# A change to a kernel

A Trainium2 kernel in raw Bass. Each change is traced through the code before it is run; then its result is given, and at the end why.

## The inputs

From the reference program:

~~~python
D_MODEL = 1024
BATCH = 1
SEQ = 1024
DEPTH = 2
CHUNK = 64
N_META = 16
DA_HEADS = 4
DA_HEAD_DIM = 64
DA_QK_W = DA_HEADS * 2 * DA_HEAD_DIM
DA_V_W = DA_HEADS * 2 * DA_HEAD_DIM
SW_HEADS = 8
SW_KV_HEADS = 2
SW_GROUP = SW_HEADS // SW_KV_HEADS
SW_HEAD_DIM = 64
SW_Q_W = SW_HEADS * SW_HEAD_DIM
SW_KV_W = SW_KV_HEADS * SW_HEAD_DIM
WINDOW = 128
WIN_CHUNKS = WINDOW // CHUNK
N_BUCKETS = 32
MAX_DISTANCE = 128
N_BIAS_HEADS = DA_HEADS + SW_HEADS
D_FF = ((8 * D_MODEL // 3 + 255) // 256) * 256
OFF_AK = DA_QK_W
OFF_AV = 2 * DA_QK_W
OFF_BQ = OFF_AV + DA_V_W
OFF_BK = OFF_BQ + SW_Q_W
OFF_BV = OFF_BK + SW_KV_W
OFF_GA = OFF_BV + SW_KV_W
OFF_GB = OFF_GA + D_MODEL
D_IN = OFF_GB + D_MODEL
ALPHA = (2 * DEPTH) ** 0.25
BETA = (8 * DEPTH) ** -0.25
LN_EPS = 1e-5
RMS_EPS = 1e-5
Q_BLOCK = 128
NEG_INF = -1e30
kernel_name = 'hybrid_diffattn_swa_sinks_streaming_encoder'
_drawn_inputs = setup_inputs
def setup_inputs(seed: int = 0) -> dict:
    key = jax.random.key(seed)
    ks = jax.random.split(key, 24)
    def nrm(k, shape, scale):
        return jax.random.normal(k, shape, jnp.float32) * scale
    return {
        'x': nrm(ks[0], (BATCH, SEQ, D_MODEL), 1.0),
        'meta_tokens': nrm(ks[1], (N_META, D_MODEL), 1.0),
        'ln_in_g': 1.0 + nrm(ks[2], (D_MODEL,), 0.05),
        'ln_in_b': nrm(ks[3], (D_MODEL,), 0.05),
        'rel_bias': nrm(ks[4], (N_BUCKETS, N_BIAS_HEADS), 0.5),
        'w_in': nrm(ks[5], (DEPTH, D_MODEL, D_IN), D_MODEL ** -0.5),
        'lambda_q1': nrm(ks[6], (DEPTH, DA_HEAD_DIM), 0.1),
        'lambda_k1': nrm(ks[7], (DEPTH, DA_HEAD_DIM), 0.1),
        'lambda_q2': nrm(ks[8], (DEPTH, DA_HEAD_DIM), 0.1),
        'lambda_k2': nrm(ks[9], (DEPTH, DA_HEAD_DIM), 0.1),
        'subln_g': 1.0 + nrm(ks[10], (DEPTH, 2 * DA_HEAD_DIM), 0.05),
        'sinks': nrm(ks[11], (DEPTH, SW_HEADS), 0.5),
        'w_proj_a': nrm(ks[12], (DEPTH, DA_V_W, D_MODEL), BETA * DA_V_W ** -0.5),
        'w_proj_b': nrm(ks[13], (DEPTH, SW_Q_W, D_MODEL), BETA * SW_Q_W ** -0.5),
        'w_out': nrm(ks[14], (DEPTH, D_MODEL, D_MODEL), BETA * D_MODEL ** -0.5),
        'ln1_g': 1.0 + nrm(ks[15], (DEPTH, D_MODEL), 0.05),
        'ln1_b': nrm(ks[16], (DEPTH, D_MODEL), 0.05),
        'w_ffn_in': nrm(ks[17], (DEPTH, D_MODEL, 2 * D_FF), D_MODEL ** -0.5),
        'w_ffn_out': nrm(ks[18], (DEPTH, D_FF, D_MODEL), BETA * D_FF ** -0.5),
        'ln2_g': 1.0 + nrm(ks[19], (DEPTH, D_MODEL), 0.05),
        'ln2_b': nrm(ks[20], (DEPTH, D_MODEL), 0.05),
    }
def setup_inputs(seed=0):
    import zlib
    import numpy as np
    out = dict(_drawn_inputs(seed))
    spreads = {}
    factors = {'meta_tokens': 2.742,
     'lambda_q1': 64.0,
     'lambda_k1': 8.0,
     'lambda_q2': 8.0,
     'lambda_k2': 8.0,
     'subln_g': 8.0,
     'sinks': 35.375}
    for name, (base, spread) in spreads.items():
        noise = np.random.default_rng([zlib.crc32(name.encode()), seed]).standard_normal(out[name].shape)
        drawn = base * np.exp(spread * noise) if base else spread * noise
        out[name] = __import__('jax').numpy.asarray(drawn.astype(out[name].dtype))
    for name, factor in factors.items():
        out[name] = (out[name] * factor).astype(out[name].dtype)
    return out
~~~

## The kernel

This version passes the check below. Parts that the changes do not touch are left out, as marked.

~~~python
import math
import numpy as np
import concourse.bass as bass
from concourse import mybir
F32 = mybir.dt.float32
F32R = mybir.dt.float32r
ALU = mybir.AluOpType
ACT = mybir.ActivationFunctionType
P = 128
DEPTH = 2
D = 1024
KT = D // P
META = 16
SEQ = 1024
TOK = META + SEQ
CHUNK = 64
DA_HEADS, SW_HEADS, SW_KV = 4, 8, 2
HD = 64
D_FF = 2816
FT = D_FF // P
FGROUPS = (8, 8, 6)
ALPHA = (2 * DEPTH) ** 0.25
LN_EPS = 1e-5
RMS_EPS = 1e-5
NEG = -1e30
N_BUCKETS, MAX_DISTANCE = 32, 128
N_BIAS = DA_HEADS + SW_HEADS
CH = [(0, 348), (348, 346), (694, 346)]
NCH = len(CH)
CW = 348
V_SLABS = 7
DA_SLABS = 8
SW_SLABS = 3
M_SLABS = 3 * KT
O_SLABS = KT
S_DA = V_SLABS
S_SW = S_DA + DA_SLABS
S_M = S_SW + SW_SLABS
S_O = S_M + M_SLABS
S_F = S_O + O_SLABS
SLABS = S_F + sum(2 * n + KT for n in FGROUPS)
TILES = 1 + SEQ // P
Q0 = [0] + [META + P * t for t in range(TILES - 1)]
NQ = [META] + [P] * (TILES - 1)
HEADS = DA_HEADS + SW_HEADS // SW_KV
BOFF = TOK - 1
BW = TOK + P
WOFF, WW = 2 * P + META, 3 * P + META
DCOL = TOK - P
SWD, SWF, SWD1, SWN, SWW = 64, 192, 208, 336, 352
SWP = 64
PC_LAM, PC_SUB, PC_SINK, PC_G1, PC_B1, PC_G2, PC_B2 = 0, 2, 3, 11, 19, 27, 35
NPAR = 43
class Lin:
    def __init__(self, c=0, t=()):
        self.c, self.t = c, tuple(t)
    def __add__(self, n):
        return Lin(self.c + n, self.t)
    def __mul__(self, n):
        return Lin(self.c * n, [(r, k * n) for r, k in self.t])
    def value(self):
        e = self.c
        for r, k in self.t:
            e = r * k + e
        return e
def at_least(n):
    return n.value() if isinstance(n, Lin) else n
def past(n):
    return at_least(n + 1)
class Groups:
    def __init__(self, n, beside):
        self.bank = [4 + i % 2 if i in beside else i % 6 for i in range(n)]
        self.total = [self.bank.count(b) for b in range(6)]
    def before(self, b, g):
        return self.bank[:g].count(b)
    def uses(self, L, b, g, per=0, reg=None):
        t = [(L, self.total[b])]
        if reg is not None:
            t.append((reg, self.before(b, g + per) - self.before(b, g)))
        return Lin(self.before(b, g), t)
    def at(self, L, g, per=0, reg=None):
        b = self.bank[g]
        assert reg is None or b == self.bank[g + per]
        count = Lin(g, [(L, len(self.bank))] + ([(reg, per)] if reg is not None else []))
        return count, b, self.uses(L, b, g, per, reg)
G_DA, G_M = 3 * S_DA, 3 * S_M
G_O = G_M + 12 * KT
G_F = G_O + 3 * O_SLABS
GR = Groups(3 * SLABS + 3 * KT, range(G_DA, G_M))
def is_da(hh):
    return hh < DA_HEADS
def p_cols(hh, i):
    if is_da(hh):
        return 0, Q0[i] + NQ[i]
    return (SWP + SWD, SWP + SWD + META) if i == 0 else (SWP + (SWD if i == 1 else 0), SWP + SWD1)
def blocks(hh, i):
    if is_da(hh):
        return [(0, META, 0, 0)] + [(META + P * j, P, 1 + j, 0) for j in range(i)]
    if i == 0:
        return [(SWP + SWD, META, 0, m) for m in range(2)]
    out = []
    for m in range(2):
        if i >= 2:
            out.append((0, P, i - 1, m))
        out += [(SWP + SWD, P, i, m), (SWP + SWF, META, 0, m)]
    return out
def batches(hh, i):
    return -(-len(blocks(hh, i)) // 4)
def runs(bl, b0):
    out = []
    for j in range(b0, min(b0 + 4, len(bl))):
        if out and out[-1][2] == bl[j][1]:
            out[-1][1] = j + 1
        else:
            out.append([j, j + 1, bl[j][1]])
    return out
TRB = [0]
# ... lines 118 to 120 left out
def term(reg, per):
    return [(reg, per)] if reg is not None else []
def slabn(L, s, per=0, reg=None):
    return Lin(s, [(L, SLABS)] + term(reg, per))
def tile(L, hh, i, reg=None):
    return Lin(TILES * hh + i, [(L, HEADS * TILES)] + term(reg, 2 * TILES))
def da_tile(L, hh, i, reg=None):
    return Lin(TILES * hh + i, [(L, DA_HEADS * TILES)] + term(reg, 2 * TILES))
def sw_tile(L, hh, i):
    return Lin(TILES * (hh - DA_HEADS) + i, [(L, (HEADS - DA_HEADS) * TILES)])
def trs(L, hh, i, reg=None):
    return Lin(TRB[TILES * hh + i], [(L, TRB[-1])] + term(reg, TRB[2 * TILES]))
def tpar(hh, i):
    return (TILES * hh + i) % 2
def steps(hhs):
    return [(hh, i) for hh in hhs for i in range(TILES)]
def fill(hh, i):
    if is_da(hh):
        return [divmod(i - 1, NCH)] if 1 <= i <= 6 else []
    return [(0, (i - 1) // 2)] if hh < HEADS - 1 and i in (1, 3, 5) else []
def fill_slab(hh):
    return S_DA + 2 * hh if is_da(hh) else S_SW + hh - DA_HEADS
def fill_group(L, hh, so, c, reg):
    return GR.at(L, 3 * (fill_slab(hh) + so) + c, 12 if reg is not None else 0, reg)
def ln_steps():
    return [(c if c < NCH else None, c - 1 if c else None) for c in range(NCH + 1)]
def bucket_onehot():
    half, exact = N_BUCKETS // 2, N_BUCKETS // 4
    d = np.arange(BW) - BOFF
    n = np.abs(d)
    large = exact + (np.log(np.maximum(n, 1).astype(np.float32) / np.float32(exact))
                     / np.float32(math.log(MAX_DISTANCE / exact)) * np.float32(half - exact)).astype(np.int32)
    b = np.where(d > 0, half, 0) + np.where(n < exact, n, np.minimum(large, half - 1))
    return (np.arange(N_BUCKETS)[:, None] == b[None, :]).astype(np.float32)
def build(nc, xT, wst, par, lnin, lamv, table, onehot, eye, outT):
    def sem(name):
        return nc.alloc_semaphore(name)
    top = [2176]
    def place(name, shape, dt=F32, at=None):
        o = top[0] if at is None else at
        end = o + -(-4 * int(np.prod(shape[1:])) // 32) * 32
        if at is None:
            top[0] = end
        return nc.alloc_sbuf_tensor_at(name, shape, dt, offset=o), end
# ... lines 165 to 171 left out
    pr, o = place("pr", [P, 2, 2, TOK], at=o)
    aT, o = place("aT", [P, 2, TILES, P], at=o)
    osb, o = place("osb", [P, P], at=o)
    junk, o = place("junk", [P, P], at=o)
# ... lines 176 to 185 left out
    T, _ = place("T", [P, 2, TOK])
# ... lines 187 to 191 left out
    parb, _ = place("parb", [P, DEPTH, NPAR])
    cur, _ = place("cur", [P, NPAR])
    lng, _ = place("lng", [P, 2 * KT])
    stat, _ = place("stat", [P, 2, 16])
# ... lines 196 to 198 left out
    SQ, STD, RSTD, HALF = 0, 4 * CW, 5 * CW, 3 * CW
    scb = [nc.alloc_psum_tensor(f"scores{m}", [P, 2 * 512], F32) for m in range(2)]
    bank = [scb[b // 2][:, 512 * (b % 2):512 * (b % 2) + 512] for b in range(4)]
    bank += [nc.alloc_psum_tensor(f"bank{i}", [P, 512], F32)[:, :] for i in range(4, 8)]
    TB, OB = bank[6], bank[7]
    brows = nc.dram_tensor("brows", [N_BIAS, BW], F32, kind="Internal").ap()
    drep = nc.dram_tensor("drep", [DA_HEADS, P, BW], F32, kind="Internal").ap()
    wrep = nc.dram_tensor("wrep", [SW_HEADS, P, WW], F32, kind="Internal").ap()
# ... lines 207 to 214 left out
    exp_ready, sink_exp, den_ready, recip_ready, coef_ready, half_ready, a_ready = (
        sem("exp_ready"), sem("sink_exp"), sem("den_ready"), sem("recip_ready"), sem("coef_ready"),
        sem("half_ready"), sem("a_ready"))
    tr_ready, tr_evac, av_ready, sq_o, ms_ready, rms_ready, o_ready, ot_ready, ot_evac = (
        sem("tr_ready"), sem("tr_evac"), sem("av_ready"), sem("sq_o"), sem("ms_ready"), sem("rms_ready"),
        sem("o_ready"), sem("ot_ready"), sem("ot_evac"))
    at_clear, pad_ready, cur_ready = sem("at_clear"), sem("pad_ready"), sem("cur_ready")
    ghi_ready, g_ready, merged = sem("ghi_ready"), sem("g_ready"), sem("merged")
# ... lines 223 to 233 left out
    BACC = 1 + NCH * KT
    MACC = 1 + NCH * (KT - 1)
# ... lines 236 to 238 left out
    def _(sp):
        for dst, src in ((ident, eye), (parb, par), (lng, lnin), (tab, table), (oh, onehot)):
            sp.dma_start(dst[:], src).then_inc(par_landed, 16)
        sp.dma_start(lamb[:], lamv.partition_broadcast(P)).then_inc(par_landed, 16)
        for c0, cw in CH:
# ... lines 244 to 254 left out
        with sp.Fori(0, DEPTH * SLABS // 2 - 1) as i:
            for j in range(2):
                sp.wait_ge(wlo_ready, at_least(Lin(1 + j, [(i, 2)])))
                sp.dma_start(wraw[:, j], wst[bass.ds(i * 2 + (2 + j), 1)].rearrange("a p k m -> p (a k) m")) \
                    .then_inc(raw_landed[j], 16)
        sp.wait_ge(wlo_ready, at_least(DEPTH * SLABS - 1))
# ... lines 261 to 265 left out
    def _(pe):
        X, G = (xhi, xlo), (ghi, glo)
        for primed in (group_ready, scores_ready, tr_ready, ot_ready):
            pe.sem_inc(primed, 1)
        def group(src, k0, nk, slot, c, g):
            _, b, uses = g
            c0, cw = CH[c]
            pe.wait_ge(bank_free[b], past(uses))
            hi, lo = src
            for k in range(k0, k0 + nk):
                for n, (w, x) in enumerate(((whi, hi), (whi, lo), (wlo, hi))):
                    mm = pe.matmul(bank[b][:, 0:cw], w[:, slot, k], x[:, k, c0:c0 + cw],
                                   start=(k == k0 and n == 0), stop=(k == k0 + nk - 1 and n == 2))
            mm.then_inc(group_ready, 1)
        def layer_norm(n):
            for c, d in ln_steps():
# ... lines 282 to 288 left out
                if d is not None:
                    c0, cw = CH[d]
                    pe.wait_ge(sqsum, at_least(n * 21 + 7 * (d + 1)))
                    if d:
                        pe.wait_ge(std_ready, at_least(n * 3 + d))
                    pe.matmul(TB[:, 0:cw], ones[:, :], acc[:, c0:c0 + cw], start=True, stop=True) \
                        .then_inc(var_ready, 1)
        def scores(L, hh, i, reg):
            q0, nq, qp = Q0[i], NQ[i], hh % 2
            t = tile(L, hh, i, reg)
            kp = qp if is_da(hh) else 0
            for m in range(2):
                rows = slice(HD * m, HD * m + HD)
                q = Q[rows, qp, q0:q0 + nq]
                if t.c or m:
                    pe.wait_ge(scores_used, past(t * 2 + (m - 1)))
                    if i == 0:
                        pe.sem_inc(pe_waits, 1)
                if is_da(hh):
                    for k0 in range(0, q0 + nq, 512):
                        kw = min(512, q0 + nq - k0)
                        if k0 < 1024:
                            dst = bank[2 * m + k0 // 512][0:nq, 0:kw]
                        else:
                            if m == 0:
                                pe.wait_ge(o_ready, past(t + (-1)))
                            else:
                                pe.wait_ge(scores_ready, past(t * 2 + 1))
                            dst = OB[0:nq, 256 + META * m:256 + META * m + kw]
                        mm = pe.matmul(dst, q, K[rows, kp, k0:k0 + kw], start=True, stop=True)
                elif i == 0:
                    mm = pe.matmul(bank[2 * m][0:nq, SWD:SWD + META], q, K[rows, kp, 0:META], start=True, stop=True)
                else:
                    prev = CHUNK if i >= 2 else 0
                    pe.matmul(bank[2 * m][:, SWD - prev:SWD + P], q, K[rows, kp, q0 - prev:q0 + P],
                              start=True, stop=True)
                    mm = pe.matmul(bank[2 * m][:, SWF:SWF + META], q, K[rows, kp, 0:META], start=True, stop=True)
                mm.then_inc(scores_ready, 1)
        def out_transpose(L, hh, i, reg):
            nq = NQ[i]
            pe.wait_ge(o_ready, past(tile(L, hh, i, reg) + 1))
            if i == 0:
                pe.sem_inc(pe_waits, 1)
            pe.transpose(TB[:, 0:nq], osb[0:nq, :], ident[0:nq, 0:nq]).then_inc(ot_ready, 1)
        def transposes(L, hh, i, reg):
            t, nq, par = tile(L, hh, i, reg), NQ[i], tpar(hh, i)
            bl, tr = blocks(hh, i), trs(L, hh, i, reg)
            pe.wait_ge(a_ready, at_least(t + 1))
            if not is_da(hh) and i >= 2:
                pe.wait_ge(pad_ready, at_least(Lin(1, [(L, 1)])))
            pe.wait_ge(ot_evac, past(t))
            if i == 0:
                pe.sem_inc(pe_waits, 1)
            for b0 in range(0, len(bl), 4):
                if b0:
                    pe.wait_ge(tr_evac, at_least(tr + b0 // 4))
                for j, (col, nk, _, m) in enumerate(bl[b0:b0 + 4]):
                    mm = pe.transpose(TB[0:nk, P * j:P * j + nq], pr[0:nq, par, m, col:col + nk],
                                      ident[0:nq, 0:nq])
                mm.then_inc(tr_ready, 1)
        def values(L, hh, i, reg):
            t, nq, par = tile(L, hh, i, reg), NQ[i], tpar(hh, i)
            bl = blocks(hh, i)
            pe.wait_ge(tr_evac, at_least(trs(L, hh, i, reg) + batches(hh, i)))
            pe.wait_ge(o_ready, past(t))
            pe.sem_inc(pe_waits, 1)
            if is_da(hh):
                if i == TILES - 2:
                    pe.wait_ge(scores_used, past(t * 2 + 4))
                    pe.sem_inc(pe_waits, 1)
                if i == 0:
                    pe.wait_ge(at_clear, at_least(Lin(1, [(L, 1)])))
                    pe.sem_inc(pe_waits, 1)
                for j, (_, nk, vt, _) in enumerate(bl):
                    v = V[0:nk, vt, bass.ds(reg * (2 * P) + P * hh, P)]
                    mm = pe.matmul(OB[:, 0:P], aT[0:nk, par, j, :], v, start=(j == 0), stop=(j == len(bl) - 1))
            else:
                per = len(bl) // 2
                for j, (_, nk, vt, m) in enumerate(bl):
                    mm = pe.matmul(OB[0:nq, HD * m:HD * m + HD], aT[0:nk, par, j, 0:nq],
                                   V[0:nk, vt, 4 * P + HD * m:4 * P + HD * m + HD],
                                   start=(j % per == 0), stop=(j % per == per - 1))
            mm.then_inc(av_ready, 1)
        def attention(L, hhs, reg):
            st = steps(hhs)
            for n in range(-1, len(st) + 1):
                if n + 1 < len(st):
                    hh, i = st[n + 1]
                    if i == 0:
                        for b in (4, 5):
                            pe.wait_ge(bank_free[b], past(GR.uses(L, b, 3 * fill_slab(hh), 12 if reg is not None else 0, reg)))
                            pe.sem_inc(pe_waits, 1)
                    scores(L, hh, i, reg)
                if 0 <= n < len(st):
                    hh, i = st[n]
                    for so, c in fill(hh, i):
                        s = fill_slab(hh) + so
                        if c == 0:
                            pe.wait_ge(wlo_ready, at_least(slabn(L, s, 4, reg) + 1))
                        group(X, 0, KT, s % 2, c, fill_group(L, hh, so, c, reg))
                if n >= 1:
                    out_transpose(L, *st[n - 1], reg)
                if 0 <= n < len(st):
                    transposes(L, *st[n], reg)
                    values(L, *st[n], reg)
        pe.wait_ge(par_landed, 96)
        for j, (c0, cw) in enumerate(((0, 512), (512, 512), (1024, BW - 1024))):
            mm = pe.matmul(bank[j][0:N_BIAS, 0:cw], tab[:, :], oh[:, c0:c0 + cw], start=True, stop=True)
        mm.then_inc(brow_psum, 1)
        pe.wait_ge(brow_ready, 1)
        pe.wait_ge(cst_ready, 3)
        layer_norm(Lin(0))
        with pe.Fori(0, DEPTH) as L:
            for s in range(V_SLABS):
                pe.wait_ge(wlo_ready, at_least(slabn(L, s) + 1))
                for c in range(NCH):
                    if s == 0:
                        pe.wait_ge(x_ready, at_least(Lin(8 * c + 8, [(L, 48)])))
                    group(X, 0, KT, s % 2, c, GR.at(L, 3 * s + c))
                if 1 <= s <= 5:
                    v = s - 1
                    for c in range(NCH):
                        _, b, uses = GR.at(L, 3 * v + c)
                        pe.wait_ge(bank_free[b], past(uses + 1))
                    for b in range(3):
                        if b != 1:
                            pe.wait_ge(vtr_used, past(Lin(3 * v + max(b - 1, 0), [(L, 15)])))
                        for j in range(4 * b, min(4 * b + 4, TILES)):
                            mm = pe.transpose(bank[6 + b % 2][0:NQ[j], P * (j - 4 * b):P * (j - 4 * b) + P],
                                              pr[:, 0, 0, Q0[j]:Q0[j] + NQ[j]], ident[:, :])
                        mm.then_inc(vtr_ready, 1)
            for b in range(4):
# ... lines 421 to 470 left out
    def _(act):
        def split_hi(sn, slot, rawn):
            act.wait_ge(raw_landed[slot], at_least(rawn))
            act.activation(whi[:, slot], wraw[:, slot], ACT.Copy).then_inc(whi_ready, 1)
        def next_hi(L, s, g, per=0, reg=None):
            act.wait_ge(group_ready, past(g[0]))
            split_hi(slabn(L, s + 1, per, reg), (s + 1) % 2,
                     Lin(16 * ((s + 1) // 2 + 1), [(L, 8 * SLABS)] + term(reg, 8 * per)))
        def evac(g, dst, c, func=ACT.Copy, scale=1.0):
            count, b, _ = g
            act.wait_ge(group_ready, past(count + 1))
            act.activation(dst, bank[b][:, 0:CH[c][1]], func, scale=scale).then_inc(bank_free[b], 1)
        def layer_norm(n, gb, k0):
            for c, d in ln_steps():
# ... lines 485 to 493 left out
                if d is not None:
                    c0, cw = CH[d]
                    act.wait_ge(var_ready, at_least(n * 3 + (d + 1)))
                    if d:
                        act.wait_ge(rstd_ready, at_least(n * 3 + d))
                    act.activation(scr[:, STD:STD + cw], TB[:, 0:cw], ACT.Sqrt, bias=cst[:, 1:2]) \
                        .then_inc(std_ready, 1)
                    for k in range(KT):
                        act.wait_ge(xn_ready, at_least(n * 24 + (8 * d + k + 1)))
                        act.activation(y[:, k, c0:c0 + cw], y[:, k, c0:c0 + cw], ACT.Identity,
                                       bias=gb[:, k0 + KT + k:k0 + KT + k + 1],
                                       scale=gb[:, k0 + k:k0 + k + 1]).then_inc(xf_ready, 1)
        def load_bias(buf, h):
            for p0, c0, c1 in ((0, 0, TOK - CHUNK), (CHUNK, TOK - CHUNK, TOK)):
                src = bass.AP(tensor=drep.tensor, offset=h * (P * BW) + (p0 * (BW - 1) + BOFF - DCOL + c0),
                              ap=[[BW - 1, P - p0], [1, c1 - c0]])
                act.dma_start(T[p0:P, buf, c0:c1], src).then_inc(bias_landed[buf], 16)
        def load_window_bias(j):
            for p0, p1, c0, w, d0 in ((0, CHUNK, 0, CHUNK, -CHUNK),
                                      (0, P, SWD, CHUNK, 0), (CHUNK, P, SWD + CHUNK, CHUNK, CHUNK),
                                      (0, P, SWF, META, -(META + P)),
                                      (0, P, SWD1, CHUNK, 0), (CHUNK, P, SWD1 + CHUNK, CHUNK, CHUNK),
                                      (0, P, SWN, META, -META)):
                src = bass.AP(tensor=wrep.tensor, offset=P * WW * j + p0 * (WW - 1) + WOFF + d0,
                              ap=[[WW - 1, p1 - p0], [4 * P * WW, 2], [1, w]])
                act.dma_start(swb[p0:p1, j % 2, :, c0:c0 + w], src).then_inc(sbias_landed[j % 2], 16)
        def exps(L, hh, i, reg):
            t, par, nq = tile(L, hh, i, reg), tpar(hh, i), NQ[i]
            c0, c1 = p_cols(hh, i)
            act.wait_ge(nmx_ready, at_least(t + 1))
            for m in range(2):
                nmx = stat[0:nq, par, 2 + m:3 + m]
                act.activation(pr[0:nq, par, m, c0:c1], pr[0:nq, par, m, c0:c1], ACT.Exp, bias=nmx,
                               accum_out=stat[0:nq, par, 4 + m:5 + m]).then_inc(exp_ready, 1)
                if not is_da(hh):
                    sink = PC_SINK + hh - DA_HEADS + 4 * m
                    act.activation(stat[0:nq, par, 6 + m:7 + m], cur[0:nq, sink:sink + 1], ACT.Exp,
                                   bias=nmx).then_inc(sink_exp, 1)
        def attention(L, hhs, reg):
            st = steps(hhs)
            for n in range(-1, len(st) + 1):
                if n + 1 < len(st) and st[n + 1][1] == 0:
                    hh = st[n + 1][0]
                    act.wait_ge(scores_used, past(tile(L, hh, 0, reg) * 2))
                    if is_da(hh):
                        load_bias((hh + 1) % 2, reg * 2 + 1 if hh == 0 else reg * (-2) + 2)
                    elif hh < HEADS - 1:
                        load_window_bias(hh + 1 - DA_HEADS)
                if n >= 1 and is_da(st[n - 1][0]):
                    hh, i = st[n - 1]
                    par, nq = tpar(hh, i), NQ[i]
                    act.wait_ge(av_ready, at_least(tile(L, hh, i, reg) + 1))
                    act.activation(junk[0:nq, :], OB[0:nq, 0:P], ACT.Square,
                                   accum_out=stat[0:nq, par, 10:11]).then_inc(sq_o, 1)
                if n + 1 < len(st):
                    exps(L, *st[n + 1], reg)
                if 0 <= n < len(st):
                    hh, i = st[n]
                    for so, c in fill(hh, i):
                        s, nxt = fill_slab(hh) + so, hh + 1
                        g = fill_group(L, hh, so, c, reg)
                        c0, cw = CH[c]
                        if c == 0:
                            next_hi(L, s, g, 4, reg)
                            act.wait_ge(scores_ready, past(tile(L, hh, 0, reg) * 2))
                        evac(g, (Q, K)[so][:, nxt % 2, c0:c0 + cw], c, scale=(0.125, 1.0)[so])
                if n >= 1:
                    hh, i = st[n - 1]
                    q0, nq = Q0[i], NQ[i]
                    act.wait_ge(ot_ready, past(tile(L, hh, i, reg) + 1))
                    if is_da(hh):
                        dst = y[:, bass.ds(reg * 2 + hh, 1), q0:q0 + nq].rearrange("p a q -> p (a q)")
                        act.activation(dst, TB[:, 0:nq], ACT.Copy, scale=cur[:, PC_SUB:PC_SUB + 1]) \
                            .then_inc(ot_evac, 1)
                    else:
                        act.activation(y[:, hh, q0:q0 + nq], TB[:, 0:nq], ACT.Copy).then_inc(ot_evac, 1)
                if 0 <= n < len(st):
                    hh, i = st[n]
                    t, par, nq = tile(L, hh, i, reg), tpar(hh, i), NQ[i]
                    bl, tr = blocks(hh, i), trs(L, hh, i, reg)
                    if n >= 2:
                        act.wait_ge(av_ready, at_least(t + (-1)))
                    for b0 in range(0, len(bl), 4):
                        act.wait_ge(tr_ready, past(tr + (b0 // 4 + 1)))
                        for a0, a1, nk in runs(bl, b0):
                            src = TB[0:nk, P * (a0 - b0):P * (a1 - b0)].rearrange("p (b q) -> p b q", q=P)
                            ins = act.activation(aT[0:nk, par, a0:a1, 0:nq], src[:, :, 0:nq], ACT.Copy)
                        ins.then_inc(tr_evac, 1)
        for primed in (*bank_free, ot_evac):
            act.sem_inc(primed, 1)
        act.wait_ge(lam_sum, 2 * DEPTH)
        act.activation(lams[:, :, :], lams[:, :, :], ACT.Exp).then_inc(lam_exp, 1)
        split_hi(Lin(0), 0, 16)
        act.wait_ge(mask_ready, 2)
        act.wait_ge(rep_landed, 16 * N_BIAS)
        load_bias(0, 0)
        act.wait_ge(cst_ready, 3)
        act.wait_ge(par_landed, 96)
        layer_norm(Lin(0), lng, 0)
        with act.Fori(0, DEPTH) as L:
            act.wait_ge(scores_used, past(Lin(0, [(L, 2 * HEADS * TILES)])))
            load_window_bias(0)
            for s in range(V_SLABS):
                next_hi(L, s, GR.at(L, 3 * s))
                for c in range(NCH):
                    c0, cw = CH[c]
                    g = GR.at(L, 3 * s + c)
                    if s < 5:
                        if c == 0 and s:
                            act.wait_ge(vtr_ready, at_least(Lin(3 * s, [(L, 15)])))
                        evac(g, pr[:, 0, 0, c0:c0 + cw], c)
                    else:
                        evac(g, (Q, K)[s - 5][:, 0, c0:c0 + cw], c, scale=(0.125, 1.0)[s - 5])
            act.wait_ge(cur_ready, at_least(Lin(1, [(L, 1)])))
            with act.Fori(0, DA_HEADS // 2) as h:
# ... lines 609 to 619 left out
            with act.Fori(0, O_SLABS // 2) as m:
                for r in range(2):
                    next_hi(L, S_O + r, GR.at(L, G_O + 3 * r, 6, m), 2, m)
            layer_norm(Lin(1, [(L, 2)]), cur, PC_G1)
            s, g, hs = S_F, G_F, 0
            for n in FGROUPS:
# ... lines 626 to 635 left out
                s, g = s + KT, g + 3 * KT
            layer_norm(Lin(2, [(L, 2)]), cur, PC_G2)
    @block.vector
    def _(dve):
# ... lines 640 to 659 left out
        def output(L, hh, i, reg):
            t, par, nq = tile(L, hh, i, reg), tpar(hh, i), NQ[i]
            dve.wait_ge(ot_ready, past(t))
            if is_da(hh):
                dve.wait_ge(rms_ready, at_least(da_tile(L, hh, i, reg) + 1))
                dve.tensor_scalar(osb[0:nq, :], OB[0:nq, 0:P], stat[0:nq, par, 12:13], None, ALU.mult) \
                    .then_inc(o_ready, 1)
            else:
                dve.wait_ge(av_ready, at_least(t + 1))
                dve.tensor_copy(osb[0:nq, :], OB[0:nq, 0:P]).then_inc(o_ready, 1)
        def combine(L, hh, i, reg):
            t, par, nq = tile(L, hh, i, reg), tpar(hh, i), NQ[i]
            c0, c1 = p_cols(hh, i)
            st = lambda a, b: stat[0:nq, par, a:b]
            p = [pr[0:nq, par, m, c0:c1] for m in range(2)]
            dve.wait_ge(exp_ready, at_least(t * 2 + 2))
            if not is_da(hh):
                s = sw_tile(L, hh, i)
                dve.wait_ge(sink_exp, at_least(s * 2 + 2))
                dve.tensor_tensor(st(4, 6), st(4, 6), st(6, 8), ALU.add).then_inc(den_ready, 1)
                dve.wait_ge(den_ready, at_least(s + 1))
            dve.reciprocal(st(8, 10), st(4, 6)).then_inc(recip_ready, 1)
            dve.wait_ge(recip_ready, at_least(t + 1))
            if is_da(hh):
                d = da_tile(L, hh, i, reg)
                dve.tensor_tensor(st(8, 10), st(8, 10), cur[0:nq, PC_LAM:PC_LAM + 2], ALU.mult).then_inc(coef_ready, 1)
                dve.wait_ge(coef_ready, at_least(d + 1))
                dve.tensor_scalar(p[0], p[0], st(8, 9), None, ALU.mult).then_inc(half_ready, 1)
                dve.wait_ge(half_ready, at_least(d + 1))
                dve.scalar_tensor_tensor(out=p[0], in0=p[1], scalar=st(9, 10), in1=p[0], op0=ALU.mult,
                                         op1=ALU.add).then_inc(a_ready, 1)
            else:
                dve.tensor_scalar(p[0], p[0], st(8, 9), None, ALU.mult)
                dve.tensor_scalar(p[1], p[1], st(9, 10), None, ALU.mult).then_inc(a_ready, 1)
        def score_tile(L, hh, i, reg, prev):
            t, par, nq, q0 = tile(L, hh, i, reg), tpar(hh, i), NQ[i], Q0[i]
            dve.wait_ge(tr_ready, past(trs(L, *(prev or (hh, i)), reg)))
            if i == 0 and is_da(hh):
                dve.wait_ge(bias_landed[hh], at_least(Lin(32, [(L, 64), (reg, 32)])))
            elif i == 0:
                dve.wait_ge(sbias_landed[hh % 2], at_least(Lin(112 * ((hh - DA_HEADS) // 2 + 1), [(L, 224)])))
            for m in range(2):
                dve.wait_ge(scores_ready, past(t * 2 + (m + 1)))
                dve.sem_inc(dve_waits, 1)
                if is_da(hh):
                    w, b0 = q0 + nq, DCOL - q0
                    bias = lambda a, b: T[0:nq, hh % 2, b0 + a:b0 + b]
                    first = min(w, 1024)
                    last = w <= 1024
                    mx = stat[0:nq, par, m:m + 1]
                    ins = dve.tensor_tensor_reduce(pr[0:nq, par, m, 0:first], scb[m][0:nq, 0:first], bias(0, first),
                                                   1.0, -3.0e38, ALU.add, ALU.max,
                                                   mx if last else stat[0:nq, par, 14 + m:15 + m])
                    if not last:
                        ins.then_inc(part_max, 1)
                        if m == 0:
                            dve.wait_ge(scores_ready, past(t * 2 + 2))
                            dve.sem_inc(dve_waits, 1)
                        dve.wait_ge(part_max, at_least(Lin(2 * hh + m + 1, [(L, 2 * DA_HEADS), (reg, 4)])))
                        dve.sem_inc(dve_waits, 1)
                        ins = dve.tensor_tensor_reduce(pr[0:nq, par, m, first:w],
                                                       OB[0:nq, 256 + META * m:256 + META * m + w - first],
                                                       bias(first, w), 1.0, stat[0:nq, par, 14 + m:15 + m],
                                                       ALU.add, ALU.max, mx)
                else:
                    sink = PC_SINK + hh - DA_HEADS + 4 * m
                    c0, c1 = p_cols(hh, i)
                    b0 = SWD1 if i == 1 else c0 - SWP
                    ins = dve.tensor_tensor_reduce(pr[0:nq, par, m, c0:c1], scb[m][0:nq, c0 - SWP:c1 - SWP],
                                                   swb[0:nq, hh % 2, m, b0:b0 + c1 - c0], 1.0,
                                                   cur[0:nq, sink:sink + 1], ALU.add, ALU.max,
                                                   stat[0:nq, par, m:m + 1])
                ins.then_inc(scores_used, 1)
            dve.wait_ge(scores_used, past(t * 2 + 2))
            dve.tensor_scalar(stat[0:nq, par, 2:4], stat[0:nq, par, 0:2], -1.0, None, ALU.mult).then_inc(nmx_ready, 1)
        def attention(L, hhs, reg):
            st = steps(hhs)
            for n in range(-1, len(st) + 1):
                if n >= 1:
                    output(L, *st[n - 1], reg)
                if 0 <= n < len(st):
                    combine(L, *st[n], reg)
                if n + 1 < len(st):
                    score_tile(L, *st[n + 1], reg, st[n] if n >= 0 else None)
        for primed in (hhi_ready, scores_used, o_ready, vtr_used):
            dve.sem_inc(primed, 1)
        dve.memset(ones[:, :], 1.0 / D).then_inc(cst_ready, 1)
        dve.memset(cst[:, 0:1], -0.5).then_inc(cst_ready, 1)
        dve.memset(cst[:, 1:2], LN_EPS).then_inc(cst_ready, 1)
        dve.wait_ge(par_landed, 96)
        for l in range(DEPTH):
            for a in range(2):
                dve.tensor_tensor_reduce(lamj[:, :], lamb[:, l, 2 * a, :], lamb[:, l, 2 * a + 1, :], 1.0, 0.0,
                                         ALU.mult, ALU.add, lams[:, l, a:a + 1]).then_inc(lam_sum, 1)
                dve.wait_ge(lam_sum, 2 * l + a + 1)
        dve.wait_ge(lam_exp, 1)
        for l in range(DEPTH):
            lam_init = 0.8 - 0.6 * math.exp(-0.3 * l)
            dve.memset(parb[:, l, PC_LAM:PC_LAM + 1], 1.0)
            dve.tensor_tensor(parb[:, l, PC_LAM + 1:PC_LAM + 2], lams[:, l, 1:2], lams[:, l, 0:1], ALU.subtract) \
                .then_inc(lam_ready, 1)
            dve.wait_ge(lam_ready, 3 * l + 1)
            dve.tensor_scalar(parb[:, l, PC_LAM + 1:PC_LAM + 2], parb[:, l, PC_LAM + 1:PC_LAM + 2], -lam_init, None,
                              ALU.add).then_inc(lam_ready, 1)
            dve.tensor_scalar(parb[:, l, PC_SUB:PC_SUB + 1], parb[:, l, PC_SUB:PC_SUB + 1], 1.0 - lam_init, None,
                              ALU.mult).then_inc(lam_ready, 1)
        dve.wait_ge(brow_psum, 1)
        for j, (c0, cw) in enumerate(((0, 512), (512, 512), (1024, BW - 1024))):
            ins = dve.tensor_copy(brow[:, c0:c0 + cw], bank[j][0:N_BIAS, 0:cw])
        ins.then_inc(brow_ready, 1)
        layer_norm(Lin(0))
        with dve.Fori(0, DEPTH) as L:
            for v in range(5):
                for b in range(3):
                    dve.wait_ge(vtr_ready, at_least(Lin(3 * v + b + 1, [(L, 15)])))
                    src = bank[6 + b % 2]
                    j0, j1 = 4 * b, min(4 * b + 4, TILES)
                    if b == 0:
                        dve.tensor_copy(V[0:META, 0, P * v:P * v + P], src[0:META, 0:P])
                        j0 = 1
                    dve.tensor_copy(V[:, j0:j1, P * v:P * v + P],
                                    src[:, P * (j0 - 4 * b):P * (j1 - 4 * b)].rearrange("p (t e) -> p t e", e=P)) \
                        .then_inc(vtr_used, 1)
            dve.wait_ge(cur_ready, at_least(Lin(1, [(L, 1)])))
# ... lines 784 to 786 left out
            attention(L, range(DA_HEADS, HEADS), None)
            dve.wait_ge(ot_evac, past(Lin(HEADS * TILES, [(L, HEADS * TILES)])))
            for c, (c0, cw) in enumerate(CH):
                for k in range(KT):
# ... lines 791 to 812 left out
            with dve.Fori(0, O_SLABS // 2) as m:
                for r in range(2):
                    for c, (c0, cw) in enumerate(CH):
                        count, b, uses = GR.at(L, G_O + 3 * r + c, 6, m)
                        yk, hk, lk = (z[:, bass.ds(m * 2 + r, 1), c0:c0 + cw].rearrange("p a q -> p (a q)")
                                      for z in (y, xhi, xlo))
                        dve.wait_ge(group_ready, past(count + 1))
# ... lines 820 to 826 left out
            for n in FGROUPS:
                with dve.Fori(0, n) as t:
                    dve.wait_ge(h_ready, past(Lin(3 * hs, [(L, 3 * FT), (t, 3)])))
                    for c, (c0, cw) in enumerate(CH):
# ... lines 831 to 836 left out
                        dve.wait_ge(bank_free[b], past(uses + 1))
                        dve.tensor_copy(ghi[:, bass.ds(t, 1), c0:c0 + cw].rearrange("p a q -> p (a q)"), hf) \
                            .then_inc(hhi_ready, 1)
                s, g, hs = s + 2 * n, g + 6 * n, hs + n
                with dve.Fori(0, KT // 2) as m:
                    for r in range(2):
                        for c, (c0, cw) in enumerate(CH):
                            count, b, _ = GR.at(L, g + 3 * r + c, 6, m)
                            yk = y[:, bass.ds(m * 2 + r, 1), c0:c0 + cw].rearrange("p a q -> p (a q)")
                            dve.wait_ge(group_ready, past(count + 1))
                            dve.scalar_tensor_tensor(out=yk, in0=yk, scalar=ALPHA if hs == n else 1.0,
                                                     in1=bank[b][:, 0:cw], op0=ALU.mult,
                                                     op1=ALU.add).then_inc(bank_free[b], 1)
# ... lines 850 to 852 left out
    def _(pool):
        def split_lo(sn, slot):
            pool.wait_ge(whi_ready, at_least(sn + 1))
            pool.tensor_tensor(wlo[:, slot], wraw[:, slot], whi[:, slot].bitcast(F32), ALU.subtract) \
                .then_inc(wlo_ready, 1)
        def next_lo(L, s, per=0, reg=None):
            split_lo(slabn(L, s + 1, per, reg), (s + 1) % 2)
        def clear_acc(n):
            if n.t:
                pool.wait_ge(var_ready, at_least(n * 3))
                pool.sem_inc(pool_waits, 1)
            pool.memset(acc[:, :], 0.0).then_inc(acc_done, 1)
        def add_y(n, src, e, c, per=0, reg=None):
            c0, cw = CH[c]
            prev = n * BACC + (1 + e)
            pool.wait_ge(acc_done, at_least(Lin(prev.c, prev.t + tuple(term(reg, per)))))
            pool.tensor_tensor(acc[:, c0:c0 + cw], acc[:, c0:c0 + cw], src, ALU.add).then_inc(acc_done, 1)
        def layer_norm(n):
            for c, d in ln_steps():
                if c is not None:
                    c0, cw = CH[c]
                    pool.wait_ge(mean_ready, at_least(n * 3 + (c + 1)))
                    for k in range(1, KT):
# ... lines 876 to 878 left out
                        if k > 1:
                            pool.wait_ge(sqsum, at_least(n * 21 + (7 * c + k - 1)))
                        pool.tensor_tensor(acc[:, c0:c0 + cw], slot(e - 1) if k == 1 else acc[:, c0:c0 + cw], slot(e),
                                           ALU.add).then_inc(sqsum, 1)
                if d is not None:
# ... lines 884 to 888 left out
        def attention(L, hhs, reg):
            st = steps(hhs)
            for n in range(-1, len(st) + 1):
                if n >= 1 and is_da(st[n - 1][0]):
                    hh, i = st[n - 1]
                    par, nq, d = tpar(hh, i), NQ[i], da_tile(L, hh, i, reg)
                    pool.wait_ge(sq_o, at_least(d + 1))
                    pool.sem_inc(pool_waits, 1)
                    pool.tensor_scalar(stat[0:nq, par, 11:12], stat[0:nq, par, 10:11], 1.0 / P, RMS_EPS, ALU.mult,
                                       ALU.add).then_inc(ms_ready, 1)
                    pool.wait_ge(ms_ready, at_least(d + 1))
                    pool.tensor_tensor(stat[0:nq, par, 12:13], stat[0:nq, par, 11:12], cst[0:nq, 0:1], ALU.pow) \
                        .then_inc(rms_ready, 1)
                if 0 <= n < len(st):
                    hh, i = st[n]
                    for so, c in fill(hh, i):
                        if c == 0:
                            next_lo(L, fill_slab(hh) + so, 4, reg)
# ... lines 907 to 920 left out
        with pool.Fori(0, DEPTH) as L:
            pool.tensor_copy(cur[:, :], parb[:, bass.ds(L, 1), :].rearrange("p a n -> p (a n)")).then_inc(cur_ready, 1)
            for s in range(V_SLABS):
                next_lo(L, s)
                if s == 0:
                    pool.memset(aT[0:META, :, 0, :], 0.0).then_inc(at_clear, 1)
            with pool.Fori(0, DA_HEADS // 2) as h:
                attention(L, (0, 1), h)
            pool.wait_ge(tr_ready, past(Lin(TRB[DA_HEADS * TILES], [(L, TRB[-1])])))
            pool.sem_inc(pool_waits, 1)
            pool.memset(pr[:, :, :, 0:SWP], 0.0).then_inc(pad_ready, 1)
# ... lines 932 to 981 left out
def _tiles(w):
    k, m = w.shape
    return w.reshape(k // P, P, m // P, P).transpose(2, 1, 0, 3)
# ... lines 985 to 1014 left out
def kernel(x, meta_tokens, ln_in_g, ln_in_b, rel_bias, w_in, lambda_q1, lambda_k1, lambda_q2, lambda_k2,
# ... lines 1016 to 1038 left out
    aps = {k: nc.dram_tensor(k, v.shape, mybir.dt.from_np(v.dtype), kind="ExternalInput").ap()
           for k, v in arrays.items()}
    outT = nc.dram_tensor("outT", (P, KT, SEQ), F32, kind="ExternalOutput").ap()
# ... lines 1042 to 1046 left out
~~~

## The check

Each version is built for the chip and then run in the instruction-level simulator with its race detector on. The run must end, and the outputs must be finite and agree with the reference within bounds. A version can fail by a data race, a semaphore race, a deadlock, NaN or inf, wrong values, a read of memory that it has not written, or a refusal by the build. The simulator fills memory that was never written with NaN and refuses most reads of bytes that still belong to an earlier tile. The race detector takes semaphore waits and drains, with what follows from them, as order. Queue order serves between TensorE's matmuls and transposes, except in the row-tile case below; on another engine it does not order a compute instruction's write after an earlier compute instruction's read, whatever the distance. It also counts as data races, when nothing orders them, two engines on one PSUM bank and 32-partition quadrant, reads included; two matmuls from different row tiles of one tiling mode into one bank and quadrant; and two Pool instructions in which different Q7 cores both read or both write the same 16 partitions, the cores being counted from each operand's start partition. A wait on an engine's compute instruction covers its earlier compute instructions. Most reads of SBUF or PSUM bytes last written under another tensor's name are refused, padding included.

## Change 1, to the kernel above

~~~diff
--- before.py
+++ after.py
@@ -324,19 +324,21 @@
                               start=True, stop=True)
                     mm = pe.matmul(bank[2 * m][:, SWF:SWF + META], q, K[rows, kp, 0:META], start=True, stop=True)
                 mm.then_inc(scores_ready, 1)
-        def out_transpose(L, hh, i, reg):
+        def out_transpose(L, hh, i, reg, batches_before):
             nq = NQ[i]
+            pe.wait_ge(tr_evac, at_least(batches_before))
+            pe.wait_ge(ot_evac, past(tile(L, hh, i, reg)))
             pe.wait_ge(o_ready, past(tile(L, hh, i, reg) + 1))
             if i == 0:
                 pe.sem_inc(pe_waits, 1)
             pe.transpose(TB[:, 0:nq], osb[0:nq, :], ident[0:nq, 0:nq]).then_inc(ot_ready, 1)
-        def transposes(L, hh, i, reg):
+        def transposes(L, hh, i, reg, first):
             t, nq, par = tile(L, hh, i, reg), NQ[i], tpar(hh, i)
             bl, tr = blocks(hh, i), trs(L, hh, i, reg)
             pe.wait_ge(a_ready, at_least(t + 1))
             if not is_da(hh) and i >= 2:
                 pe.wait_ge(pad_ready, at_least(Lin(1, [(L, 1)])))
-            pe.wait_ge(ot_evac, past(t))
+            pe.wait_ge(ot_evac, past(t if first else t + (-1)))
             if i == 0:
                 pe.sem_inc(pe_waits, 1)
             for b0 in range(0, len(bl), 4):
@@ -386,10 +388,12 @@
                         if c == 0:
                             pe.wait_ge(wlo_ready, at_least(slabn(L, s, 4, reg) + 1))
                         group(X, 0, KT, s % 2, c, fill_group(L, hh, so, c, reg))
+                if 0 <= n < len(st):
+                    transposes(L, *st[n], reg, n == 0)
                 if n >= 1:
-                    out_transpose(L, *st[n - 1], reg)
+                    last = st[min(n, len(st) - 1)]
+                    out_transpose(L, *st[n - 1], reg, trs(L, *last, reg) + batches(*last))
                 if 0 <= n < len(st):
-                    transposes(L, *st[n], reg)
                     values(L, *st[n], reg)
         pe.wait_ge(par_landed, 96)
         for j, (c0, cw) in enumerate(((0, 512), (512, 512), (1024, BW - 1024))):
@@ -545,6 +549,28 @@
                     act.wait_ge(av_ready, at_least(tile(L, hh, i, reg) + 1))
                     act.activation(junk[0:nq, :], OB[0:nq, 0:P], ACT.Square,
                                    accum_out=stat[0:nq, par, 10:11]).then_inc(sq_o, 1)
+                if 0 <= n < len(st):
+                    hh, i = st[n]
+                    t, par, nq = tile(L, hh, i, reg), tpar(hh, i), NQ[i]
+                    bl, tr = blocks(hh, i), trs(L, hh, i, reg)
+                    if n >= 2:
+                        act.wait_ge(av_ready, at_least(t + (-1)))
+                    for b0 in range(0, len(bl), 4):
+                        act.wait_ge(tr_ready, past(tr + (b0 // 4 + 1)))
+                        for a0, a1, nk in runs(bl, b0):
+                            src = TB[0:nk, P * (a0 - b0):P * (a1 - b0)].rearrange("p (b q) -> p b q", q=P)
+                            ins = act.activation(aT[0:nk, par, a0:a1, 0:nq], src[:, :, 0:nq], ACT.Copy)
+                        ins.then_inc(tr_evac, 1)
+                if n >= 1:
+                    hh, i = st[n - 1]
+                    q0, nq = Q0[i], NQ[i]
+                    act.wait_ge(ot_ready, past(tile(L, hh, i, reg) + 1))
+                    if is_da(hh):
+                        dst = y[:, bass.ds(reg * 2 + hh, 1), q0:q0 + nq].rearrange("p a q -> p (a q)")
+                        act.activation(dst, TB[:, 0:nq], ACT.Copy, scale=cur[:, PC_SUB:PC_SUB + 1]) \
+                            .then_inc(ot_evac, 1)
+                    else:
+                        act.activation(y[:, hh, q0:q0 + nq], TB[:, 0:nq], ACT.Copy).then_inc(ot_evac, 1)
                 if n + 1 < len(st):
                     exps(L, *st[n + 1], reg)
                 if 0 <= n < len(st):
@@ -557,28 +583,6 @@
                             next_hi(L, s, g, 4, reg)
                             act.wait_ge(scores_ready, past(tile(L, hh, 0, reg) * 2))
                         evac(g, (Q, K)[so][:, nxt % 2, c0:c0 + cw], c, scale=(0.125, 1.0)[so])
-                if n >= 1:
-                    hh, i = st[n - 1]
-                    q0, nq = Q0[i], NQ[i]
-                    act.wait_ge(ot_ready, past(tile(L, hh, i, reg) + 1))
-                    if is_da(hh):
-                        dst = y[:, bass.ds(reg * 2 + hh, 1), q0:q0 + nq].rearrange("p a q -> p (a q)")
-                        act.activation(dst, TB[:, 0:nq], ACT.Copy, scale=cur[:, PC_SUB:PC_SUB + 1]) \
-                            .then_inc(ot_evac, 1)
-                    else:
-                        act.activation(y[:, hh, q0:q0 + nq], TB[:, 0:nq], ACT.Copy).then_inc(ot_evac, 1)
-                if 0 <= n < len(st):
-                    hh, i = st[n]
-                    t, par, nq = tile(L, hh, i, reg), tpar(hh, i), NQ[i]
-                    bl, tr = blocks(hh, i), trs(L, hh, i, reg)
-                    if n >= 2:
-                        act.wait_ge(av_ready, at_least(t + (-1)))
-                    for b0 in range(0, len(bl), 4):
-                        act.wait_ge(tr_ready, past(tr + (b0 // 4 + 1)))
-                        for a0, a1, nk in runs(bl, b0):
-                            src = TB[0:nk, P * (a0 - b0):P * (a1 - b0)].rearrange("p (b q) -> p b q", q=P)
-                            ins = act.activation(aT[0:nk, par, a0:a1, 0:nq], src[:, :, 0:nq], ACT.Copy)
-                        ins.then_inc(tr_evac, 1)
         for primed in (*bank_free, ot_evac):
             act.sem_inc(primed, 1)
         act.wait_ge(lam_sum, 2 * DEPTH)
@@ -735,10 +739,10 @@
         def attention(L, hhs, reg):
             st = steps(hhs)
             for n in range(-1, len(st) + 1):
+                if 0 <= n < len(st):
+                    combine(L, *st[n], reg)
                 if n >= 1:
                     output(L, *st[n - 1], reg)
-                if 0 <= n < len(st):
-                    combine(L, *st[n], reg)
                 if n + 1 < len(st):
                     score_tile(L, *st[n + 1], reg, st[n] if n >= 0 else None)
         for primed in (hhi_ready, scores_used, o_ready, vtr_used):
~~~

### Trace

1. Hunks in order.
 - PE `out_transpose`: gains `batches_before`, plus waits on `tr_evac` and `ot_evac`; touches TB (bank 6) and osb.
 - PE `transposes`: gains `first`; its `ot_evac` wait becomes `past(t if first else t + (-1))`.
 - PE `attention`: order becomes scores(n+1), fill group(n), transposes(n), out_transpose(n-1), values(n).
 - ACT `attention`: the TB-to-aT copies of tile n and the TB-to-y copy of tile n-1 move ahead of exps(n+1) and the fill evacuation, and swap with each other.
 - DVE `attention`: combine(n) moves ahead of output(n-1).
 - No shape, allocation or semaphore is new.

2. Can transposes(n) overwrite TB too early? The primed `ot_evac` holds 1 + evacuations, so `past(x)` demands x real evacuations. With first tile t=0 the wait needs 0. At n=1, t=1, it needs 0, and no out_transpose has been issued yet. At n=2, t=2, it needs 1: tile 0, written by out_transpose in trip 1. At n=10 it needs 9, so tile 8 is out. The preceding out_transpose is always tile n-2, which is exactly the last one demanded.

3. TB also held the batches of tile n-1. values(n-1) has `pe.wait_ge(tr_evac, at_least(trs(L, hh, i, reg) + batches(hh, i)))` followed by `pe.sem_inc(pe_waits, 1)`, ahead of transposes(n). Inside a tile, later batches keep `tr + b0 // 4`. For tile 8 of a DA head, 9 blocks make 3 batches, and batches 1 and 2 wait for 1 and 2 evacuations.

4. out_transpose(n-1) writes TB after transposes(n). The new count is `trs(L, *last, reg) + batches(*last)`. At n=1 it covers tiles 0 and 1: each has one batch (1 and 2 blocks), so the wait is 2. At n=17 of a DA pair it covers all batches of the pair. At n=18, `min(n, len(st) - 1)` gives 17, so the same total is asked again and is already met. ACT has therefore finished reading the last batch. The second wait, `ot_evac` past tile(n-1), needs evacuations through tile n-2. No TB overlap or bank conflict remains.

5. Boundary between calls: the second DA pair starts at t=18 with `first` true and asks 18 evacuations, tile 17 included. SW starts at t=36 and asks 36. At n=1 there, t=37 also asks 36. The loops match these calls since `term(reg, 2 * TILES)` adds 18.

6. Row tiles: META tiles contract 16 rows, the others 128. Tile 0 out_transpose against tile 1 transposes: ACT's `tr_evac` stands between, and its i == 0 branch puts `sem_inc` after all three waits. Tile 2 transposes then wait for tile 0's `ot_evac`. Every changed neighbour pair on TB is separated by a semaphore rather than by queue order.

7. Does ACT write aT before its reader has finished? The moved block retains `act.wait_ge(av_ready, at_least(t + (-1)))` for n >= 2, which covers values(n-2), the last reader of that parity. For n = 0 and 1, the previous call ended with ACT waiting for `ot_ready` of its last tile, which followed `o_ready` and so `av_ready`. The `at_clear` memset sits on Pool before the later `next_lo` increments that PE waits for in the V slabs, so it precedes tr_ready of tile 0; the lost position after exps carried nothing needed.

8. Does the earlier y copy meet unfinished data? It waits `ot_ready` past(tile+1), hence out_transpose(n-1) itself. It touches no buffer of exps or of the fill evacuation. Its y range is written at the same logical tile as before.

9. DVE swap: a_ready(n) no longer implies output(n-1). Users of that implication are the question. values(n) overwrites OB, but has `pe.wait_ge(o_ready, past(t))`, t real outputs, through n-1. out_transpose(n-1) waits `past(tile + 1)`. The scores of tile 8 into OB columns 256 up wait `o_ready` `past(t + (-1))`, covering output(n-1). The square on ACT precedes output through sq_o, ms_ready and rms_ready. osb is protected by `dve.wait_ge(ot_ready, past(t))`.

10. stat and pr: combine(n) writes columns 8:10 of parity n; output(n-1) reads column 12 of the other parity. score_tile(n+1) reuses pr of parity n-1 and waits tr_ready through tile n-1, whose transposes are in PE trip n-1. Pool's next write to column 12 of a parity waits sq_o, behind values and their o_ready wait. These uses stay ordered.

11. Cycle hunt in a middle DA trip n. ACT square(n-1) needs values(n-1), trip n-1. Pool then does rms(n-1). PE does scores(n+1) and the fill, whose bank was freed by an earlier evacuation and whose slab was split earlier. DVE combine(n) needs exps(n), ACT trip n-1. PE transposes(n) run; ACT copies them. DVE output(n-1) needs rms(n-1) and out_transpose(n-2), both available. PE out_transpose(n-1) follows; ACT copies to y. DVE score_tile(n+1), ACT exps(n+1), then `next_hi` and evac. Pool's `next_lo` comes after its rms, so waiting for that late `next_hi` blocks nothing in this trip.

12. Special trip: st[n] is tile 7 and st[n+1] is tile 8. scores wait output(n-1), which waits combine(n), which needs only exps(n) from ACT trip n-1. ACT reached those after copying tile n-1 batches and evacuating n-2, all in PE trip n-1. No loop. values(7) then wait `scores_used` of tile 8, for which DVE needs nothing of values(7). The next head's start needs bank 4 and 5 evacuations from i <= 6, already done.

13. First trip: n=-1 has scores and exps only. n=0 has no out_transpose and ACT copies one batch. Last trip: DVE output, PE out_transpose, ACT y copy. The SW trips lack rms and the square; output waits av_ready(n-1), from trip n-1. The `pad_ready` memset waits for the transposes through tile 35, complete before the SW transposes with i >= 2 that wait for it.

14. Semaphore order: tr_evac and ot_evac are incremented by ACT alone, in one order each; ot_ready increments are now separated by the `ot_evac` wait. Left-out lines (layer_norm bodies, weight stream) are not judged. The moved operands are unchanged, so their engine legality is too.

15. Weighing: the riskiest new access is out_transpose(n-1) writing TB straight after the batches of tile n, closed by `pe.wait_ge(tr_evac, at_least(batches_before))`; its mirror is closed by the `t + (-1)` wait on `ot_evac`. No fault was found; the forecast is that the version passes.

Verdict before the run: it passes the check (chance of passing: 93 in 100).

### Result

The version passed the check.

## Why change 1 passed

A near version failed with a data race:

~~~text
PsumBankConflict: PSUM bank conflict (core 0): PE WRITE(bank6) and the earlier Activation READ(bank6) both use PSUM bank 6, partitions 0-31, and nothing orders them: the earlier instruction is Activation instruction #738 and engine PE is only synchronized with Activation instructions through #737.
Prior Instruction I-7455 : ACT Activation wait:S[ot_ready]>=R[Activation_tmp_7435] out=[dt.float32@y_65_set+8064:[[8320, 128], [1, 128]]] in=[dt.float32@bank6_set:[[512, 128], [1, 128]], 0, 1, 0] func=ActivationFunctionType.Copy  update:S[ot_evac]++1
[cut]
~~~

From that version to this one:

~~~diff
--- before.py
+++ after.py
@@ -328,4 +328,5 @@
             nq = NQ[i]
             pe.wait_ge(tr_evac, at_least(batches_before))
+            pe.wait_ge(ot_evac, past(tile(L, hh, i, reg)))
             pe.wait_ge(o_ready, past(tile(L, hh, i, reg) + 1))
             if i == 0:
~~~

The tightest place is the drain trip of the SW call. At n=36 there is no `transposes`, so no `ot_evac` wait of its own precedes `out_transpose` of step 35. ACT's copy of step 34 out of TB may still be running. `batches_before` does not cover it: the change puts that copy after step 35's `tr_evac` increment. In the old order the copy came before the batches, so the `tr_evac` wait in `values` covered it.

`o_ready` does not cover it either: the SW branch of `output` needs `ot_ready` and `av_ready`, both from PE. In a DA drain the chain `rms_ready`, `ms_ready`, `sq_o` reaches ACT's Square, issued after the y copy.

The line that closes it is `pe.wait_ge(ot_evac, past(tile(L, hh, i, reg)))` in `out_transpose`, the only line by which the near version differs. Its message fits: the unordered ACT read writes y at 8064 = 7*1040 + 784, which is hh=7, i=7, that is step 34 of 0 to 35. PE is synchronized only through #737, one instruction before that copy, #738. The PE write is likely the `out_transpose` of (7, 8); its line is cut. The bank-conflict rule comes from the check and the message; the Trainium skill's PSUM page also calls such an overlap a hardware error.

The trace in hindsight. The forecast was right. Step 4 decided it: "The second wait, `ot_evac` past tile(n-1), needs evacuations through tile n-2", which at n=36 of the SW call is step 34. The step did not say that this wait alone orders that trip, and its last trip by hand was the DA one, n=18; step 15 named other waits as the closing lines.

Step 13 is false in "n=-1 has scores and exps only": ACT also issues `load_bias` or `load_window_bias` there, and DVE runs `score_tile`. The slip changes nothing.

The pass settles the cycle hunt of steps 11 and 12 and the DVE swap of steps 9 and 10 for the simulator. Step 14 set the left-out lines aside; none was needed. The chip was not run.

To carry over. When two users of one PSUM bank swap places in a software-pipelined loop, recheck the drain trip, where one user is absent, and in each branch: a count that formerly covered the other engine's read may now be incremented before it.
